# A change to a kernel

A Trainium2 kernel in Tile. Each change is traced through the code before it is run; then its result is given, and at the end why.

## The inputs

From the reference program:

~~~python
D_MODEL = 1024
BATCH = 1
SEQ = 256
DEPTH = 2
CHUNK = 64
Q_BLOCK = 128
EPS = 1e-6
MAX_OFFSET = 4096
HG_HEADS = 4
HG_DK = 128
HG_DV = 128
HG_WIDTH = HG_HEADS * HG_DV
MLA_HEADS = 8
MLA_NOPE = 64
MLA_ROPE = 32
MLA_V = 64
MLA_Q_LORA = 384
MLA_KV_LORA = 256
MLA_DQK = MLA_NOPE + MLA_ROPE
MLA_WIDTH = MLA_HEADS * MLA_V
ROPE_BASE = 10000.0
N_EXPERTS = 16
N_GROUPS = 4
EXPERTS_PER_GROUP = N_EXPERTS // N_GROUPS
TOPK_GROUPS = 1
TOP_K = 2
D_EXPERT = 512
IN_SIZES = (HG_HEADS * HG_DK,
            HG_HEADS * HG_DK,
            HG_HEADS * HG_DV,
            HG_WIDTH,
            MLA_Q_LORA,
            MLA_KV_LORA,
            MLA_ROPE,
            2 * D_MODEL)
IN_COLS = int(sum(IN_SIZES))
IN_SPLITS = tuple(int(v) for v in np.cumsum(IN_SIZES)[:-1])
GRID_W = 64
CTX_LEN = 256
N_MIXERS = 4
BLOCK = 128
WINDOW = 128
WIN_HEADS = 16
WIN_KV = 4
WIN_HD = 64
AX_HEADS = 8
AX_KV = 2
AX_HD = 128
ML_HEADS = 4
ML_DK = 128
ML_DV = 256
ML_CHUNK = 128
D_FF = 2816
def setup_inputs(seed=0):
    out = dict(first_inputs(seed))
    for name, value in second_inputs(seed + 1).items():
        if name != "x":
            out[name + "_2"] = value
    return out
def setup_inputs(seed=0):
    import zlib
    import numpy as np
    out = dict(_drawn_inputs(seed))
    spreads = {}
    factors = {'norm1_g': 3.889,
     'hg_lb_logits': 3.277,
     'hg_norm_g': 3.274,
     'q_norm_g': 3.676,
     'kv_norm_g': 5.863,
     'win_q_norm_2': 8.0,
     'win_k_norm_2': 8.0,
     'win_sink_2': 8.0}
    for name, (base, spread) in spreads.items():
        noise = np.random.default_rng([zlib.crc32(name.encode()), seed]).standard_normal(out[name].shape)
        drawn = base * np.exp(spread * noise) if base else spread * noise
        out[name] = jnp.asarray(drawn.astype(out[name].dtype))
    for name, factor in factors.items():
        out[name] = (out[name] * factor).astype(out[name].dtype)
    return out
~~~

## The kernel

This version passes the check below. Parts that the changes do not touch are left out, as marked.

~~~python
from contextlib import ExitStack, contextmanager, nullcontext
import numpy as np
import concourse.bass as bass
import concourse.tile as tile
from concourse import mybir
from concourse._compat import with_exitstack
F32 = mybir.dt.float32
F32R = mybir.dt.float32r
BF = mybir.dt.bfloat16
I32 = mybir.dt.int32
AF = mybir.ActivationFunctionType
OP = mybir.AluOpType
# ... lines 13 to 15 left out
T = 256
KD = D // 128
EPS = 1e-6
NE = 16
SL = 64
# ... lines 21 to 30 left out
def _tables(which):
# ... lines 32 to 34 left out
    def put(name, a):
# ... lines 36 to 38 left out
        at = sum(x.shape[1] for x in parts)
        _CONST_PARTS[name] = (at, a.shape[1])
# ... lines 41 to 58 left out
    put("slots", np.broadcast_to(np.arange(SL), (128, SL)))
# ... lines 60 to 81 left out
class Obj:
    pass
@with_exitstack
def tile_kernel(ctx, tc, A, out, dbg=None, stop=None):
    nc = tc.nc
    uid = [0]
    def nm(p="t"):
        uid[0] += 1
        return f"{p}_{uid[0]}"
    def pool(name, bufs=1, space=None, es=ctx):
        kw = dict(name=name, bufs=bufs)
        if space is not None:
            kw["space"] = space
        return es.enter_context(tc.tile_pool(reuse_waits="tile", **kw))
# ... lines 96 to 99 left out
    ring = pool("ring", bufs=6)
    def ctile(shape, dt=F32, name=None):
        n = name or nm("c")
        return const.tile(shape, dt, name=n, tag=n)
    V, S, G, PE = nc.vector, nc.scalar, nc.gpsimd, nc.tensor
# ... lines 105 to 116 left out
    def widen(es, n):
        ext = pool(nm("ringx"), n, es=es)
        rings.extend([ext] * n)
        es.callback(lambda: [rings.remove(ext) for _ in range(n)])
# ... lines 121 to 125 left out
    cst = ctile([128, _TABLES["tables"].shape[1]], name="cst")
# ... lines 127 to 141 left out
    def stage_rows(i, st, queue):
        at = 0
        for name, r in _ROWS[i]:
# ... lines 145 to 148 left out
            else:
                a = A[name]
                pat = {1: "(n p) -> n p", 2: "l (n p) -> (l n) p", 3: "l k (n p) -> (l k n) p"}[len(a.shape)]
# ... lines 152 to 155 left out
    tp = pool("trig", 1, es=tp_es)
# ... lines 157 to 160 left out
    nc.scalar.dma_start(posi, A["positions"][0:1, :].to_broadcast([128, T]))
    rbias = ctile([128, NE], name="rbias")
    sink = ctile([128, 16], name="sink")
    wrt = ctile([128, KD, 2 * NE], name="wrt")
    wnorm = ctile([128, 2], name="wnorm")
    def later_rows():
        nc.sync.dma_start(rbias, A["router_bias"][None, :].to_broadcast([128, NE]))
        nc.sync.dma_start(sink, A["win_sink_2"].to_broadcast([128, 16]))
# ... lines 169 to 174 left out
    ones = ctile([128, 128], name="ones")
    V.memset(ones, 1.0)
    epsc = ctile([128, 1], name="epsc")
    V.memset(epsc, EPS)
    onec = ctile([128, 1], name="onec")
    V.memset(onec, 1.0)
    xT = ctile([128, KD, T], name="xT")
    cols = ctile([128, ncol], name="cols")
    cact = ctile([128, 24], name="cact")
# ... lines 184 to 204 left out
    crep = [ctile([128, KD, 31 + SLOTS], name=f"crep{b}") for b in range(2)]
# ... lines 206 to 216 left out
    sg24 = ctile([128, 24], name="sg24")
# ... lines 218 to 221 left out
    for t in range(2):
        for g in range(2):
# ... lines 224 to 226 left out
            evac(xT[:, 4 * g:4 * g + 4, 128 * t:128 * t + 128], ps.rearrange("p (k t) -> p k t", k=4))
    put_cols(par, 1, first[1])
    par_es.close()
    cosp = ctile([128, T], name="cosp")
    sinp = ctile([128, T], name="sinp")
    with tp_es:
# ... lines 233 to 238 left out
        V.tensor_scalar(n_, n_, 12582912.0, None, op0=OP.add)
        V.tensor_scalar(n_, n_, 12582912.0, None, op0=OP.subtract)
        c1 = 6.28125
        c2 = float(np.float32(2 * np.pi - c1).view(np.int32) & np.int32(-4096)) if False else float(
            np.array(np.array(2 * np.pi - c1, np.float32).view(np.int32) & np.int32(-8192), np.int32).view(np.float32))
        c3 = float(2 * np.pi - c1 - c2)
        cur = ang
        for cc in (c1, c2, c3):
            V.scalar_tensor_tensor(r_, n_, -cc, cur, op0=OP.mult, op1=OP.add)
            cur = r_
        pi = float(np.float32(3.1415925))
        V.tensor_scalar(r_, r_, pi, -pi, op0=OP.min, op1=OP.max)
        S.activation(sinp, r_, AF.Sin)
        V.scalar_tensor_tensor(n_, r_, -1.0, r_, op0=OP.mult, op1=OP.max)
        V.tensor_scalar(n_, n_, -1.0, float(np.pi / 2), op0=OP.mult, op1=OP.add)
        S.activation(cosp, n_, AF.Sin)
# ... lines 255 to 262 stand in the diff
    V.tensor_copy(identb, ident)
    chunkb = ctile([128, 128], BF, name="chunkb")
    V.memset(chunkb, 0.0)
    V.memset(chunkb[0:64, 64:128], NEG)
    exp_ln_tables()
    lb = ctile([128, 2, 4], name="lb")
    lg = colr("hg_lb_logits", 0, 8).rearrange("p (l h) -> p l h", l=2)
    lbt = ctile([128, 4, 4], name="lbt")
    V.tensor_tensor(lbt[:, 0], lg[:, 0], lg[:, 1], OP.max)
    for l in range(2):
        V.tensor_tensor(lbt[:, 1 + l], lg[:, l], lbt[:, 0], OP.subtract)
        S.activation(lbt[:, 1 + l], lbt[:, 1 + l], AF.Exp)
    V.tensor_tensor(lbt[:, 3], lbt[:, 1], lbt[:, 2], OP.add)
# ... lines 276 to 280 left out
    def ada_init(key):
        m = Obj()
        m.t = ctile([128, 2, 48], name=f"mod{key}")
        mods[key] = m
        return m
    def ada_group(key, js, P, sp):
# ... lines 287 to 293 left out
        for i in range(n):
            for s in range(2):
                for g in range(4):
                    PE.matmul(ps[32 * g:32 * g + 32], crep[blk][:, 4 * s + g, SLOTS - 1 - i:SLOTS + 31 - i], w[i][s][:, g],
                              start=(i + s == 0), stop=(i == n - 1 and s == 1), skip_group_check=True)
# ... lines 299 to 309 left out
        done.update((key, j) for j in js)
    def mod(key, part, k, v=0):
        assert (key, 2 * part + k // 4) in done
        return mods[key].t[:, v, 8 * part + k:8 * part + k + 1]
    def gain(key, part, gname, goff, name, v=0, t=None, half=None):
        hs = range(2) if half is None else (half,)
        assert {(key, 2 * part + h) for h in hs} <= done
        if t is None:
            t = ctile([128, KD], name=name)
# ... lines 319 to 322 left out
    def rstd_of(sumps, n, dst):
        S.activation(dst, sumps, AF.Ln, scale=1.0 / n, bias=epsc[:dst.shape[0]])
# ... lines 325 to 330 left out
    def norm_stats(x, pp, sp, also):
        ps = pp.tile([128, 512], F32, name=nm("ps"), tag="ps")
        for k in range(KD):
            sq = sp.tile([128, T], F32, name=nm("sq"), tag="sq")
            after_square(S.activation(sq, x[:, k], AF.Square))
            also(k)
            PE.matmul(ps[:, :T], ones, sq, start=(k == 0), stop=(k == KD - 1))
        r = sp.tile([128, T], F32, name=nm("rs"), tag="rs", bufs=1)
# ... lines 339 to 343 left out
    def norm_split(x, gn, sh, pp, sp, w, hh=None, hl=None, before=None, late=None):
        if late is not None:
            r = norm_stats(x, pp, sp, lambda k: None)
            for k in range(KD):
                V.tensor_tensor(w[k], x[:, k], r, OP.mult)
            for half, gn in late():
                for k in range(4 * half, 4 * half + 4):
                    if k % 2:
                        S.activation(w[k], w[k], AF.Identity, scale=gn[:, k:k + 1], bias=sh(k))
                    else:
                        V.tensor_scalar(w[k], w[k], gn[:, k:k + 1], sh(k), op0=OP.mult, op1=OP.add)
                    split_to(hh[:, k], hl[:, k], w[k])
            return
        if before is None:
            r = norm_stats(x, pp, sp, lambda k: V.tensor_scalar(w[k], x[:, k], gn[:, k:k + 1], None, op0=OP.mult))
        else:
            ps = pp.tile([128, 2, T], F32, name=nm("ps"), tag="ps")
            for k in range(KD):
                sq = sp.tile([128, 2, T], F32, name=nm("sq"), tag="sq")
                after_square(S.activation(sq[:, 0], x[:, k], AF.Square))
                V.tensor_scalar(x[:, k], x[:, k], before[:, k:k + 1], None, op0=OP.mult)
                S.activation(sq[:, 1], x[:, k], AF.Square)
                PE.matmul(ps.rearrange("p a b -> p (a b)"), ones, sq.rearrange("p a b -> p (a b)"), start=(k == 0), stop=(k == KD - 1))
                V.tensor_scalar(w[k], x[:, k], gn[:, k:k + 1], None, op0=OP.mult)
            r1 = sp.tile([128, T], F32, name=nm("r1"), tag="r1", bufs=1)
            r = sp.tile([128, T], F32, name=nm("rs"), tag="rs", bufs=1)
            rstd_of(ps[:, 0], D, r1)
            V.tensor_tensor(r, r1, r1, OP.mult)
            V.tensor_tensor(r, r, ps[:, 1], OP.mult)
            rstd_of(r, D, r)
            V.tensor_tensor(r, r, r1, OP.mult)
        for k in range(KD):
            (G if k % 4 == 3 else V).tensor_tensor(w[k], w[k], r, OP.mult)
            if hh is None:
                S.activation(w[k], w[k], AF.Identity, bias=sh(k))
            else:
                S.activation(hh[:, k], w[k], AF.Identity, bias=sh(k))
                V.scalar_tensor_tensor(hl[:, k], w[k], sh(k), hh[:, k].bitcast(F32), op0=OP.add, op1=OP.subtract)
        if before is not None:
            for k in range(KD):
                V.tensor_tensor(x[:, k], x[:, k], r1, OP.mult)
    def pair(hlp, shape):
        n = int(np.prod(shape))
        assert n <= 1024
        r = []
        for p in ("hi", "lo"):
            t = hlp.tile([128, 1024], F32R, name=nm(p), tag="hl")[:, :n]
            if len(shape) > 1:
                names = "abcd"[:len(shape)]
                t = t.rearrange("p (%s) -> p %s" % (" ".join(names), " ".join(names)), **dict(zip(names, shape)))
# ... lines 394 to 408 left out
    def mm3(ps, wh, wl, ah, al, start, stop):
        PE.matmul(ps, wh, ah, start=start, stop=False, skip_group_check=True)
        PE.matmul(ps, wh, al, start=False, stop=False, skip_group_check=True)
        PE.matmul(ps, wl, ah, start=False, stop=stop, skip_group_check=True)
    def dense2(pp, ws, a, kc, k0=0, tag="mm"):
        ps = pp.tile([128, 2, T], F32, name=nm("mm"), tag=tag)
        for k in range(kc):
            for b, (wh, wl) in enumerate(ws):
                n = wh.shape[2]
# ... lines 418 to 434 left out
    def token_mix(l):
        key = (0, l)
        with ExitStack() as es:
            sp_ = pool("tms", 1, es=es)
            half = pool("half", HALVES, es=es)
            hp = pool("h", 1, es=es)
            hlp = pool("hl", 8, es=es)
            bufs = {"t1": 6, "z": 6, "t2": 4, "ad": 1, "mk": 1, "at": 2, "st3": 2, "kpe": 1, "rq": 1, "tb": 1, "sm": 4}
            class SP:
                def tile(self, shape, dt, name=None, tag=None, bufs=None, bufs_=bufs):
                    tag = {"sq": "t1", "rs": "t1", "adas": "ad", "s2": "t2", "p": "t2", "pT": "t2", "adar": "sm"}.get(tag, tag)
                    return sp_.tile(shape, dt, name=name, tag=tag, bufs=bufs_[tag])
            sp = SP()
            pp = pool("tmp", 1, PSUM, es)
            def H(shape=(128, 2, T), dt=F32):
                return half.tile(list(shape), dt, name=nm("half"), tag="half")
            class PP:
                def tile(self, shape, dt, name=None, tag=None):
                    return pp.tile(shape, dt, name=name, tag=tag, bufs={"ps": 1, "ad": 1, "mm": 3, "lv": 2, "o": 1}[tag])
            P = PP()
            cst1 = hp.tile([128, _TABLES["tables1"].shape[1]], F32, name="cst1")
# ... lines 456 to 460 left out
            def bc2(x):
                return x[:, None, :].to_broadcast([x.shape[0], 2, T])
# ... lines 463 to 470 left out
            def first_mods():
                del todo[:4]
                t = ctile([128, KD], name="gn1_0")
# ... lines 474 to 484 left out
            norm_split(xT, None if l == 0 else gn1(), lambda k: mod(key, 0, k), P, sp, [wt[k // 2][:, k % 2] for k in range(KD)], hh, hl,
# ... lines 486 to 517 left out
            def query(s):
# ... lines 519 to 522 left out
                sq = H()
                sigmoid_(sq, r.q)
                V.scalar_tensor_tensor(r.q, r.q, float(128 ** -0.5), sq, op0=OP.mult, op1=OP.mult)
# ... lines 526 to 531 left out
                V.tensor_tensor(kd.rearrange("p h (c t) -> p (h c) t", t=64), bl,
                                bl[:, :, 63:64].to_broadcast([128, 8, 64]), OP.subtract)
# ... lines 534 to 557 left out
            def states(s):
# ... lines 559 to 568 left out
                for i in range(2):
                    for c in range(3):
                        rw = slice(64 * (c % 2), 64 * (c % 2) + 64)
                        PE.matmul(at_[c % 2][:, 2 * (c // 2) + i], kdt[rw, c // 2, i], r.vt[rw, c // 2, 128 * i:128 * i + 128],
                                  start=(i == 0 and c < 2), stop=(i == 1), skip_group_check=True)
# ... lines 574 to 578 left out
            def decays(s):
                r = R[s]
                r.Z = []
                for m in (2, 4, 8, 16, 32, 64):
# ... lines 583 to 585 left out
                    (G if m in (4, 16, 64) else V).tensor_tensor(zb, bb, bb[:, :, mh - 1:mh].to_broadcast([128, n, m]), OP.subtract)
# ... lines 587 to 592 left out
            def recur(s):
                r = R[s]
                po = P.tile([128, 2, T], F32, name=nm("o"), tag="o")
                for i in range(2):
                    for t in range(2):
                        ts = slice(128 * t, 128 * t + 128)
                        mk = sp.tile([128, 7, 128], F32, name=nm("mk"), tag="mk")
                        for j0, j1 in ((0, 4), (4, 7)):
                            ps = P.tile([128, 4, 128], F32, name=nm("lv"), tag="lv")
                            for j in range(j0, j1):
                                a_, b_ = (r.Z[j][:, i, ts], r.Z[j][:, i, ts]) if j < 6 else (r.kk[:, i, ts], r.q[:, i, ts])
                                PE.matmul(ps[:, j - j0], a_, b_, start=(j == j0), stop=(j == j1 - 1), skip_group_check=True)
# ... lines 605 to 608 left out
                        PE.matmul(o[:, ts], r.vt[:, t, 128 * i:128 * i + 128], at, start=(t == 0 and i == 0), stop=False, skip_group_check=True)
                        for c in (2 * t, 2 * t + 1):
                            if c:
                                cs = slice(64 * c, 64 * c + 64)
                                PE.matmul(o[:, cs], r.st[:, i, c - 1] if c < 3 else r.st3[:, i], r.qi[:, i, cs], start=False, stop=False,
                                          skip_group_check=True)
# ... lines 615 to 627 left out
            def latent(ps, e, g):
                s_ = sp.tile([128, T], F32, name=nm("sq"), tag="sq")
# ... lines 630 to 643 left out
            def rope_key():
# ... lines 645 to 659 left out
                for j in range(5):
                    PE.matmul(pq[:, j // 3], ones, squares[j], start=(j == 0), stop=(j in (2, 4)), skip_group_check=True)
# ... lines 662 to 682 left out
            def keys_values():
                raw = load_w(A["w_kv_up"][l], 0, 2, 0, 1024)
                rv = raw.rearrange("p k (h d) -> p k h d", h=8)
                for s in range(2):
# ... lines 687 to 692 left out
                    for b in range(2):
                        kx = M.kx[2 * s + b] = H()
                        for r in (64, 96):
                            S.copy(kx[r:r + 32], M.kpe[r:r + 32, None, :].to_broadcast([32, 2, T]))
# ... lines 697 to 717 left out
            def attend():
                for hb in range(4):
# ... lines 720 to 722 left out
                    for e in range(2):
# ... lines 724 to 726 left out
                        for t, sl in tiles:
                            PE.matmul(ps[:, sl], M.qx[hb][:, e, 128 * t:128 * t + 128], M.kx[hb][:, e, :128 * (t + 1)],
                                      start=(t == 0), stop=False, skip_group_check=True)
                            PE.matmul(ps[:, sl.stop - 128:sl.stop], identb, chunkb, start=False, stop=True, skip_group_check=True)
# ... lines 731 to 740 left out
                    for e in range(2):
# ... lines 742 to 748 left out
                        PE.matmul(o, M.vt[0][:, 64 * hd:64 * hd + 64], pT[:, 0:256], start=True, stop=False, skip_group_check=True)
                        PE.matmul(o[:, 128:256], M.vt[1][:, 64 * hd:64 * hd + 64], pT[:, 256:384], start=False, stop=True,
                                  skip_group_check=True)
# ... lines 752 to 755 left out
            def branch_gate(n, j):
                ps = proj(2720 + 1024 * j, n, (V, G))
                x_ = sig[n, j] = H()
                V.tensor_scalar(x_, ps, CLAMP, None, op0=OP.max)
                sigmoid_(x_, x_)
# ... lines 761 to 796 left out
                V.tensor_tensor(sig[n, 0], sig[n, 0], sig[n, 1], OP.add)
                ada(f"m{n}")
                mg_h.append(H(dt=F32R))
                mg_l.append(H(dt=F32R))
                split_act(mg_h[n], mg_l[n], sig[n, 0])
            mga = (lambda k: mg_h[k // 2][:, k % 2]), (lambda k: mg_l[k // 2][:, k % 2])
            for n in range(4):
                ps = dense2(P, split_w(load_w(A["w_out"][l], 0, 8, 256 * n, 256), hlp, 8), mga, 8)
                for e in range(2):
                    V.scalar_tensor_tensor(xT[:, 2 * n + e], ps[:, e], mod(key, 2, 2 * n + e), xT[:, 2 * n + e], op0=OP.mult, op1=OP.add)
                ada(f"o{n}")
        dump(f"x_tm{l}", xT)
# ... lines 809 to 815 stand in the diff
            def ps_(tag="gu", shape=(128, 512)):
                return pp.tile(list(shape), F32, name=nm("ps"), tag=tag, bufs={"gu": 2, "t": 1, "y": 1, "yT": 1}[tag])
            class PP:
# ... lines 819 to 833 stand in the diff
                PE.transpose(lgt[:, 128 * t:128 * t + 128], lgs[:, 128 * t:128 * t + 128], ident)
            rt = mp.tile([128, 9, 2, NE], F32, name="rt")
            sc_, bi, mb, oh1, oh2, tmp, msk, cmb, pos = (rt[:, i] for i in range(9))
            V.tensor_reduce(sc_, lgt[:, 0:T].rearrange("p (t g e) -> p t e g", t=2, g=4)[:, :, 0:NE], axis=AX.X, op=OP.add)
            V.tensor_scalar(sc_, sc_, CLAMP, None, op0=OP.max)
            sigmoid_(sc_, sc_)
            V.tensor_tensor(bi, sc_, rbias[:, None, :].to_broadcast([128, 2, NE]), OP.add)
            b4 = bi.rearrange("p t (g e) -> p (t g) e", e=4)
            gt = mp.tile([128, 9, 8], F32, name="gt")
            V.tensor_tensor(gt[:, 0], b4[:, :, 0], b4[:, :, 1], OP.max)
            V.tensor_tensor(gt[:, 1], b4[:, :, 0], b4[:, :, 1], OP.min)
            V.tensor_tensor(gt[:, 2], b4[:, :, 2], b4[:, :, 3], OP.max)
# ... lines 846 to 853 left out
            mx = mp.tile([128, 4, 2], F32, name="mx")
            def bc(x, n):
                return x[:, :, None].to_broadcast([128, 2, n])
            def first_max(dst, v, wt, n):
                V.tensor_reduce(mx[:, 0], v, axis=AX.X, op=OP.max)
                V.tensor_tensor(dst, v, bc(mx[:, 0], n), OP.is_equal)
                V.tensor_tensor(dst, dst, wt[:, None, :].to_broadcast([128, 2, n]), OP.mult)
# ... lines 861 to 863 left out
            gme = gm[:, :, :, None].to_broadcast([128, 2, 4, 4])
# ... lines 865 to 867 left out
            V.tensor_tensor(m4, m4, gt[:, 8].rearrange("p (t g) -> p t g", t=2)[:, :, :, None].to_broadcast([128, 2, 4, 4]), OP.add)
# ... lines 869 to 877 left out
            mkb = mp.tile([128, 2, NE], BF, name="mkb")
            V.tensor_copy(mkb, msk)
            pc = ps_("t")
            PE.matmul(pc[:, 0:16], trib, mkb[:, 0], start=True, stop=True, skip_group_check=True)
            PE.matmul(pc[:, 16:32], onesb, mkb[:, 0], start=False, stop=False, skip_group_check=True)
            PE.matmul(pc[:, 16:32], trib, mkb[:, 1], start=False, stop=True, skip_group_check=True)
            PE.matmul(pc[:, 32:48], onesb, mkb[:, 0], start=False, stop=False, skip_group_check=True)
            PE.matmul(pc[:, 32:48], onesb, mkb[:, 1], start=False, stop=True, skip_group_check=True)
            cnt = mp.tile([1, NE], I32, name="cnt")
# ... lines 887 to 889 left out
            ht = [mp.tile([128, 2, D], F32R, name=f"ht{i}") for i in range(2)]
            slots = C("slots")
            for t in range(2):
                for g in range(2):
                    ps = ps_("gu")
                    for k in range(4):
                        PE.transpose(ps[:, 128 * k:128 * k + 128], hf[:, 4 * g + k, 128 * t:128 * t + 128], ident)
# ... lines 897 to 899 left out
            def gather(dst, cols_):
                for k0 in range(0, KD, 2):
                    ps = ps_("gu")
                    for k in range(k0, k0 + 2):
                        for t in range(2):
                            for i in range(2):
                                PE.matmul(ps[:, (k - k0) * T:(k - k0) * T + T], ht[i][:, t, 128 * k:128 * k + 128], cols_(t),
                                          start=(k == k0 and t == 0 and i == 0), stop=(t == 1 and i == 1), skip_group_check=True)
                    evac(dst[:, k0:k0 + 2], ps.rearrange("p (k n) -> p k n", n=T))
            def scatter_tab(pg, es_, wc, tabs, tag="t"):
                m = len(es_)
                n = m * SL
                pw = sp.tile([128, 2, 2 * SL], F32, name=nm("pw"), tag="pw", bufs=1)
                ps = ps_(tag)
                for t in range(2):
                    V.tensor_tensor(pw[:, t, :n].rearrange("p (e s) -> p e s", e=m), pg(t).bitcast(F32).rearrange("p (e s) -> p e s", e=m),
                                    cmb[:, t, es_[0]:es_[0] + m, None].to_broadcast([128, m, SL]), OP.mult)
                    PE.transpose(ps[:n, 128 * t:128 * t + 128], pw[:, t, :n], ident)
                j = sp.tile([128, T], BF, name=nm("jk"), tag="jk", bufs=1)
                S.activation(j[:n], ps[:n, :T], AF.Copy, accum_out=wc[:n])
                for i, (pt, w) in enumerate(tabs):
                    for r in (0, 64):
                        V.tensor_scalar(pt[r:r + 64], ps[SL * i:SL * i + SL, :T], 0.0, None, op0=OP.is_gt)
# ... lines 923 to 930 stand in the diff
                    m = PE.matmul(ps[64:128], xg[:, k, off:off + SL], wu[k // 4][:, k % 4], start=(k == 0), stop=(k == KD - 1), skip_group_check=True)
                return m
            def gate_up_few(ps, xg, off, wg, wu, ks=range(KD)):
                for k in ks:
                    for i, w in enumerate((wg, wu)):
                        for c in range(2):
                            r = 64 * i + 32 * c
                            m = PE.matmul(ps[r:r + 32, 0:256], xg[:, k, off:off + SL // 2], w[k // 4][:, k % 4, 256 * c:256 * c + 256],
                                          start=(k == 0), stop=(k == KD - 1), skip_group_check=True)
                return m
            def swiglu(ps, tag):
                n = ps.shape[1]
                x_ = sp.tile([128, 512], F32, name=nm("gx"), tag=tag, bufs=1)[64:128, 0:n]
                S.activation(x_, ps[0:64], AF.Silu)
                V.tensor_tensor(x_, x_, ps[64:128], OP.mult)
                return x_
            def turn(x_, he):
                pt = ps_("t")
                for j in range(4):
                    PE.transpose(pt[:, SL * j:SL * j + SL], x_[:, 128 * j:128 * j + 128], ident[64:128, 64:128])
                V.tensor_copy(he, pt[:, :4 * SL].rearrange("p (j s) -> p j s", j=4))
            def turn_few(x_, he):
                V.memset(he[:, :, SL // 2:], 0.0)
                pt = ps_("t")
                for j in range(2):
                    PE.transpose(pt[:, SL * j:SL * j + SL], x_[:, 128 * j:128 * j + 128], ident[64:128, 64:128])
                V.tensor_copy(he[:, :, 0:SL // 2].rearrange("p (c j) s -> p j c s", c=2),
                              pt[:, :2 * SL].rearrange("p (j c s) -> p j c s", j=2, c=2))
            def down(he, wd, w, y, tag):
                py = ps_(tag)
                for j in range(4):
                    PE.matmul(py[0:64], he[:, j], wd[j // 2][:, j % 2, 0:512], start=(j == 0), stop=(j == 3), skip_group_check=True)
                    m = PE.matmul(py[64:128], he[:, j], wd[j // 2][:, j % 2, 512:1024], start=(j == 0), stop=(j == 3), skip_group_check=True)
                    if j == 1:
                        yield m.ins
                S.activation(y[0], py, AF.Copy, scale=w)
                V.scalar_tensor_tensor(y[1], py, w, y[0].bitcast(F32), op0=OP.mult, op1=OP.subtract)
                yield m.ins
# ... lines 969 to 971 left out
            def scatter(y, pt):
                for i in range(2):
                    for k in range(4):
                        for h in range(2):
                            r = slice(64 * h, 64 * h + 64)
                            PE.matmul(yT[:, 4 * h + k], y[i][r, 128 * k:128 * k + 128], pt[r], start=False, stop=False, skip_group_check=True)
            def beyond(e, w, level):
                at = SL if level == 1 else SL * level - SL // 2
                po = sp.tile([128, 2], F32, name=nm("po"), tag="po", bufs=1)
                pg = sp.tile([128, 2, 2 * SL], F32R, name=nm("pg"), tag="pgo", bufs=1)
                for t in range(2):
                    V.tensor_scalar(po[:, t:t + 1], pos[:, t, e:e + 1], float(-at), None, op0=OP.add)
                    for h in range(2):
                        V.tensor_scalar(pg[:, t, SL * h:SL * h + SL], slots, po[:, t:t + 1], None, op0=OP.is_equal)
                xr = sp.tile([128, 512], F32, name=nm("xr"), tag="gxo", bufs=1)
                for h in range(2):
                    ps = ps_("y" if h else "gu")
                    for t in range(2):
                        for i in range(2):
                            PE.matmul(ps, pg[:, t], ht[i][:, t, 512 * h:512 * h + 512], start=(t == 0 and i == 0),
                                      stop=(t == 1 and i == 1), skip_group_check=True)
# ... lines 993 to 997 left out
                xo = sp.tile([128, KD, SL], F32, name=nm("xo"), tag="xo", bufs=1)
                evac(xo.rearrange("p (h j) s -> p j h s", h=2), ps.rearrange("p (j h s) -> p j h s", j=4, h=2))
                ptl = sp.tile([128, T], F32R, name=nm("pto"), tag="pto", bufs=1)
                wc = sp.tile([128, 2], F32, name=nm("wc"), tag="wc", bufs=1)
                scatter_tab(lambda t: pg[:, t, 0:SL], [e], wc[:, 0:1], [(ptl, wc[:, 1:2])])
# ... lines 1003 to 1005 left out
                x_ = swiglu(ps[:, 0:256 if level == 1 else 512], "gxo")
                yield m.ins
                he = sp.tile([128, 4, SL], F32, name=nm("heo"), tag="heo", bufs=1)
                (turn_few if level == 1 else turn)(x_, he)
                y = [sp.tile([128, 512], F32R, name=nm("yo"), tag=f"yo{i}", bufs=1) for i in range(2)]
                for m in down(he, w[2], wc[:, 1:2], y, "gu"):
                    pass
                yield m
                scatter(y, ptl)
                if at + SL < T:
                    with tc.If(counts[e % 4] > (at + SL // 2 if level == 1 else at + SL)):
                        run(beyond(e, w, level + 1))
            order = [(e, j, i) for e in range(NE) for j in range(2) for i in range(2 if j else 4)]
            wts = {}
            nld = [0]
            def load_ahead(n):
                while n and order:
                    e, j, i = order.pop(0)
                    nld[0] += 1
                    q = nc.gpsimd if nld[0] > 16 and nld[0] % 2 else None
                    w = load_w(A["w_down"][l, e], 256 * i, 2, 0, 1024, q) if j else load_w(A["w_up" if i % 2 else "w_gate"][l, e], 512 * (i // 2), 4, 0, 512, q)
# ... lines 1027 to 1045 stand in the diff
                    gather(xg, lambda t: PG[:, t])
                load_ahead(6 if e else 16)
# ... lines 1048 to 1055 stand in the diff
                        scatter_tab(lambda t: PG[:, t, SL * (e % 4):SL * (e % 4) + 2 * SL], [e, e + 1], wc, [tabs[e], tabs[e + 1]], "gu")
                def gated(ks=range(KD), ps=None):
                    ps = ps or ps_("gu")
                    gate_up(ps, xg, SL * (e % 4), w[0], w[1], ks)
                    return swiglu(ps, "gx") if KD - 1 in ks else ps
                with tc.If(counts[e % 4] > SL // 2) as many:
                    with tc.If(counts[e % 4] > SL) as longer:
                        more = beyond(e, w, 1)
                        ps = gated(range(4))
                        next(more)
                        x_ = gated(range(4, KD), ps)
# ... lines 1067 to 1073 stand in the diff
                            next(now)
                        with tc.issue_after(next(more)):
                            run(now)
                        run(more)
                    with longer.Else():
# ... lines 1079 to 1085 stand in the diff
                    gate_up_few(ps, xg, SL * (e % 4), w[0], w[1])
# ... lines 1087 to 1093 stand in the diff
                V.scalar_tensor_tensor(xT[:, k], yT[:, k], mod(key, 5, k), xT[:, k], op0=OP.mult, op1=OP.add)
        tables_left[0] = True
        dump(f"x_moe{l}", xT)
    def win_attention(l, key):
        with ExitStack() as es:
            hp = pool("wh", 1, es=es)
            hlp = pool("whl", 12, es=es)
            wp = pool("wbig", 1, es=es)
            cst2 = wp.tile([128, _TABLES["tables2"].shape[1]], F32, name="cst2")
            nc.scalar.dma_start(cst2, A["tables2"])
            def C(name):
                a, n = _CONST_PARTS[name]
                return cst2[:, a:a + n]
            bandb = wp.tile([128, 2, 128], BF, name="bandb")
            V.tensor_copy(bandb, C("band").rearrange("p (a b) -> p a b", a=2))
            sp = pool("wsm", 2, es=es)
            pp = pool("wps", 1, PSUM, es)
            class PP:
                def tile(self, shape, dt, name=None, tag=None):
                    tag = {"ad": "ps"}.get(tag, tag)
                    return pp.tile(shape, dt, name=name, tag=tag, bufs={"ps": 3, "mm": 4, "o": 1}[tag])
# ... lines 1115 to 1120 left out
            class Blocks:
                def __init__(self, tag):
                    self.t = [sp.tile([128, 2, T], F32, name=nm(tag), tag=tag, bufs=4) for _ in range(4)]
                def __getitem__(self, at):
                    return self.t[at[1] // 2][:, at[1] % 2]
            gn = gain(key, 1, "norm_mix_2", 8 * l, f"gm_{l}")
            wx = Blocks("pw")
            norm_split(xT, gn, lambda k: mod(key, 0, k), P, sp, [wx[:, k] for k in range(KD)], hh, hl, before=colr("final_g", 0, KD))
            dump("x_first", xT)
# ... lines 1130 to 1139 left out
            norm_split(cT, gc, lambda k: mod(key, 0, k, 1), P, sp, [cT[:, k] for k in range(KD)], ch, cl)
# ... lines 1141 to 1143 left out
            def bc2(x):
                return x[:, None, :].to_broadcast([128, 2, T])
# ... lines 1146 to 1148 left out
            def head_norm(ps, gcol, turn):
# ... lines 1150 to 1153 left out
                if turn:
# ... lines 1155 to 1158 left out
                if turn:
                    b_ = sp.tile([128, 2, T], F32, name=nm("rb"), tag="sq")
# ... lines 1161 to 1171 left out
            for c, (a, th, tl) in enumerate(((h, hh, hl), (hc, ch, cl))):
                ps = dense2(P, wk, a, 8)
                x_ = head_norm(ps, wnorm[:, 1:2], c == 0)
                for p in range(2):
                    ph = slice(64 * p, 64 * p + 64)
                    for d in (p, 1 - p):
                        S.copy(kh[64 * d:64 * d + 64, p:4:2, c], x_[ph])
                    for d in range(2):
                        V.tensor_tensor(kl[64 * d:64 * d + 64, p:4:2, c], x_[ph], kh[ph, p:4:2, c].bitcast(F32), OP.subtract)
                evac(vt[:, 2 * c:2 * c + 2], dense_tok(P, wv, th, tl))
            qs = [x.rearrange("p (a b) t -> p a b t", b=2) for x in (ch, cl)]
            for g in range(2):
                for s in range(2):
                    ps = dense2(P, split_w(load_w(w_qkv, 0, 8, 512 * g + 256 * s, 256), hlp, 8), h, 8)
                    x_ = head_norm(ps, wnorm[:, 0:1], True)
                    for p in range(2):
                        ph, pl = slice(64 * p, 64 * p + 64), slice(64 - 64 * p, 128 - 64 * p)
                        hi = qs[g][ph, 2 * s:2 * s + 2, p]
                        S.copy(hi, x_[ph])
                        V.tensor_tensor(qs[g][pl, 2 * s:2 * s + 2, p], x_[ph], hi.bitcast(F32), OP.subtract)
# ... lines 1192 to 1194 left out
            for u in range(16):
# ... lines 1196 to 1199 left out
                sm = sp.tile([128, 16], F32, name=nm("smw"), tag="smw", bufs=4)
                for e in range(2):
                    qe, pe = qs[hb // 4][:, hb % 4, e, ts], slice(64 * e, 64 * e + 64)
                    PE.matmul(sc[e], qe, kh[:, kv].rearrange("p a b -> p (a b)"), start=True, stop=False, skip_group_check=True)
                    PE.matmul(sc[e], qe[pe], kl[pe, kv].rearrange("p a b -> p (a b)"), start=False, stop=False, skip_group_check=True)
                for e in range(2):
                    PE.matmul(sc[e][:, 128 * (1 - t):128 * (1 - t) + 128], identb, bandb[:, t], start=False, stop=True, skip_group_check=True)
                    V.tensor_reduce(sm[:, e:e + 1], sc[e], axis=AX.X, op=OP.max)
                V.scalar_tensor_tensor(sm[:, 2:4], sm[:, 0:2], -scale, nsink[:, 2 * hb:2 * hb + 2], op0=OP.mult, op1=OP.min)
                p_ = [sp.tile([128, 512], F32, name=nm("pw"), tag="pw", bufs=4) for _ in range(2)]
# ... lines 1210 to 1216 left out
                for e in range(2):
# ... lines 1218 to 1224 left out
                    pT.append(sp.tile([128, 4, 128], F32, name=nm("pTw"), tag="pTw", bufs=4))
# ... lines 1226 to 1230 left out
                for j in range(4):
                    for e in range(2):
                        PE.matmul(po[64 * e:64 * e + 64, 0:128], vt[:, j, 64 * kv:64 * kv + 64], pT[e][:, j], start=(j == 0), stop=(j == 3),
                                  skip_group_check=True)
# ... lines 1235 to 1237 left out
        dump(f"x_mix{l}", xT)
    def residual_dense(w_src, a, key, P, hlp):
        a = act(*a)
        for g in range(2):
            for s in range(2):
                ps = dense2(P, split_w(load_w(w_src, 0, 8, 512 * g + 256 * s, 256), hlp, 8), a, 8)
                for e in range(2):
                    n = 4 * g + 2 * s + e
                    V.scalar_tensor_tensor(xT[:, n], ps[:, e], mod(key, 2, n), xT[:, n], op0=OP.mult, op1=OP.add)
# ... lines 1247 to 1250 left out
    def short_conv(l, key):
        with ExitStack() as es:
            hp = pool("sh", 1, es=es)
            hlp = pool("shl", 8, es=es)
            sp = pool("ssm", 2, es=es)
            pp = pool("sps", 1, PSUM, es)
            class PP:
                def tile(self, shape, dt, name=None, tag=None):
                    tag = {"ad": "ps"}.get(tag, tag)
                    return pp.tile(shape, dt, name=name, tag=tag, bufs={"ps": 2, "mm": 6}[tag])
# ... lines 1261 to 1265 left out
            gn = gain(key, 1, "norm_mix_2", 8 * l, f"gm_{l}")
            wt = [sp.tile([128, 2, T], F32, name=nm("wt"), tag=t) for t in ("y", "y", "d", "d")]
            norm_split(xT, gn, lambda k: mod(key, 0, k), P, sp, [wt[k // 2][:, k % 2] for k in range(KD)], hh, hl)
# ... lines 1269 to 1283 left out
        dump(f"x_mix{l}", xT)
    def conv_ffn(l, key):
        with ExitStack() as es:
            widen(es, 2)
            hp = pool("fh", 1, es=es)
            hlp = pool("fhl", 16, es=es)
            sp = pool("fsm", 2, es=es)
            pp = pool("fps", 1, PSUM, es)
            class PP:
                def tile(self, shape, dt, name=None, tag=None):
                    tag = {"ad": "ps"}.get(tag, tag)
                    return pp.tile(shape, dt, name=name, tag=tag, bufs={"ps": 1, "mm": 3, "yT": 1}[tag])
# ... lines 1296 to 1298 left out
            gn = gain(key, 4, "norm_ffn_2", 8 * l, f"gf_{l}")
            wt = [sp.tile([128, 2, T], F32, name=nm("wt"), tag=t) for t in ("d0", "d0", "d1", "d1")]
            norm_split(xT, gn, lambda k: mod(key, 3, k), P, sp, [wt[k // 2][:, k % 2] for k in range(KD)], hh, hl)
            ada_fill(f"ffn{l}.n", P, sp)
            w_up, w_dn = A["ffn_w_up_2"][l], A["ffn_w_down_2"][l]
            yT = pp.tile([128, KD, T], F32, name=nm("yT"), tag="yT")
            first = [True] * 4
            nb = FF // 128
            def down(g, zh, zl, wd):
                for k in range(2):
                    wdh, wdl = wd[k]
                    last = g + k == nb - 1
                    for n in range(KD):
                        ns = slice(128 * n, 128 * n + 128)
                        mm3(yT[:, n], wdh[:, ns], wdl[:, ns], zh[:, k], zl[:, k], first[n // 2], last)
                        first[n // 2] = False
            pend = None
            for g0 in range(0, nb, 4):
                n4 = min(4, nb - g0)
                for s in range(n4 // 2):
# ... lines 1319 to 1343 left out
                    if pend:
                        down(*pend)
                    pend = (g0 + 2 * s, zh, zl, wd)
                ada_fill(f"ffn{l}.g{g0 // 4}", P, sp)
            down(*pend)
            for n in range(KD):
                V.scalar_tensor_tensor(xT[:, n], yT[:, n], mod(key, 5, n), xT[:, n], op0=OP.mult, op1=OP.add)
        dump(f"x_ffn{l}", xT)
# ... lines 1352 to 1363 left out
    def finish():
        with ExitStack() as es:
            fp = pool("fin", 1, es=es)
            pp = pool("finp", 2, PSUM, es)
            o = fp.tile([128, 2, D], F32, name="o")
            for t in range(2):
                for g in range(2):
                    ps = pp.tile([128, 512], F32, name=nm("ps"), tag="ps")
                    for k in range(4):
                        PE.transpose(ps[:, 128 * k:128 * k + 128], xT[:, 4 * g + k, 128 * t:128 * t + 128], ident)
# ... lines 1374 to 1387 left out
        key = (1, l)
# ... lines 1389 to 1400 left out
def kernel(**inputs):
# ... lines 1402 to 1405 left out
    for name in _INS + list(_TABLES):
        a = _TABLES[name] if name in _TABLES else np.ascontiguousarray(inputs[name])
        arrays[f"in_{name}_dram"] = a
        aps[name] = nc.dram_tensor(f"in_{name}_dram", a.shape, mybir.dt.from_np(a.dtype), kind="ExternalInput").ap()
# ... lines 1410 to 1414 left out
~~~

## The check

Each version is built for the chip and then run in the instruction-level simulator with its race detector on. The run must end, and the outputs must be finite and agree with the reference within bounds. A version can fail by a data race, a semaphore race, a deadlock, NaN or inf, wrong values, a read of memory that it has not written, or a refusal by the build. The simulator fills memory that was never written with NaN and refuses most reads of bytes that still belong to an earlier tile. Tile gives a tile its slot at its first write; tiles of one tag take their slots in the order in which the code first writes them, while other ready work may be reordered; a deadlock over slots is found when the kernel is built. The race detector takes semaphore waits and drains, with what follows from them, as order. Queue order serves between TensorE's matmuls and transposes, except in the row-tile case below; on another engine it does not order a compute instruction's write after an earlier compute instruction's read, whatever the distance. It also counts as data races, when nothing orders them, two engines on one PSUM bank and 32-partition quadrant, reads included; two matmuls from different row tiles of one tiling mode into one bank and quadrant; and two Pool instructions in which different Q7 cores both read or both write the same 16 partitions, the cores being counted from each operand's start partition. A wait on an engine's compute instruction covers its earlier compute instructions. Most reads of SBUF or PSUM bytes last written under another tensor's name are refused, padding included.

## Change 1, to the kernel above

~~~diff
--- before.py
+++ after.py
@@ -255,8 +255,6 @@
         V.tensor_scalar(sinp, sinp, C("ropesign"), None, op0=OP.mult)
     trib = ctile([128, 128], BF, name="trib")
     V.tensor_copy(trib, C("tri"))
-    zerob = ctile([128, 512], BF, name="zerob")
-    V.memset(zerob, 0.0)
     onesb = ctile([128, 128], BF, name="onesb")
     V.memset(onesb, 1.0)
     identb = ctile([128, 128], BF, name="identb")
@@ -809,7 +807,7 @@
     def moe(l):
         key = (0, l)
         with ExitStack() as es:
-            widen(es, 10)
+            widen(es, 11)
             mp = pool("moe", 1, es=es)
             sp = pool("moes", 2, es=es)
             pp = pool("moep", 1, PSUM, es)
@@ -819,15 +817,23 @@
                 def tile(self, shape, dt, name=None, tag=None):
                     return ps_("gu")
             P = PP()
+            class SP:
+                n = 0
+                def tile(self, shape, dt, name=None, tag=None, bufs=None):
+                    if tag == "sq":
+                        self.n += 1
+                        return sp.tile([128, 512], F32, name=name, tag=("gx", "gxo")[self.n % 2], bufs=1)[:, 0:T]
+                    return sp.tile([128, 4, SL], F32, name=name, tag="heo", bufs=1).rearrange("p a b -> p (a b)")
+            sn = SP()
             hf = mp.tile([128, KD, T], F32, name="hf", tag="b8", bufs=1)
             gn = gain(key, 4, "norm2_g", 8 * l, f"gn2_{l}")
-            norm_split(xT, gn, lambda k: mod(key, 3, k), P, sp, [hf[:, k] for k in range(KD)])
+            norm_split(xT, gn, lambda k: mod(key, 3, k), P, sn, [hf[:, k] for k in range(KD)])
             dump(f"hf{l}", hf)
             lgp = ps_("t")
             for k in range(KD):
                 g = k % 4
                 PE.matmul(lgp[32 * g:32 * g + 32, 0:T], wrt[:, k], hf[:, k], start=(k < 4), stop=(k >= 4), skip_group_check=True)
-            lgs = sp.tile([128, T], F32, name=nm("lgs"), tag="sq")
+            lgs = sn.tile([128, T], F32, name=nm("lgs"), tag="sq")
             S.copy(lgs, lgp[:, 0:T])
             lgt = ps_("t")
             for t in range(2):
@@ -923,8 +929,9 @@
                         V.tensor_copy(w[r:r + 64], wc[SL * i:SL * i + SL])
             yT = ps_("yT", (128, KD, T))
             for i in range(4):
-                PE.matmul(yT[:, 2 * i:2 * i + 2].rearrange("p a b -> p (a b)"), zerob[:, 0:128], zerob, start=True, stop=False,
-                          skip_group_check=True)
+                zero = chunkb[64:128]
+                PE.matmul(yT[:, 2 * i:2 * i + 2].rearrange("p a (b c) -> p (a b) c", c=128), zero, zero[:, None, :].to_broadcast([64, 4, 128]),
+                          start=True, stop=False, skip_group_check=True)
             def gate_up(ps, xg, off, wg, wu, ks=range(KD)):
                 for k in ks:
                     PE.matmul(ps[0:64], xg[:, k, off:off + SL], wg[k // 4][:, k % 4], start=(k == 0), stop=(k == KD - 1), skip_group_check=True)
@@ -1027,19 +1034,19 @@
                     wts.setdefault((e, j), []).append(w)
                     n -= 1
             tabs = {}
-            hes = [mp.tile([128, 4, SL], F32, name=f"he{i}") for i in range(2)]
+            he_ = mp.tile([128, 4, SL], F32, name="he")
             y_ = [mp.tile([128, 512], F32R, name=f"y{i}") for i in range(2)]
             def place(i):
                 if i >= 0:
                     scatter(y_, tabs[i][0])
             def outputs(i):
-                return down(hes[i % 2], wts[i, 1], tabs[i][1], y_, "y")
+                return down(he_, wts[i, 1], tabs[i][1], y_, "y")
             for e in range(NE):
                 g = e // 4
                 if e % 4 == 0:
                     _, counts = nc.values_load_multi_w_load_instructions(cnt[0:1, e:e + 4], min_val=0, max_val=T)
                     xg = mp.tile([128, KD, 4 * SL], F32, name=nm("xg"), tag="b8", bufs=1)
-                    PG = mp.tile([128, 2, 4 * SL], F32R, name=nm("PG"), tag="PG", bufs=2)
+                    PG = mp.tile([128, 2, 4 * SL], F32R, name=nm("PG"), tag="PG", bufs=1)
                     for t in range(2):
                         V.tensor_tensor(PG[:, t].rearrange("p (e s) -> p e s", s=SL), slots[:, None, :].to_broadcast([128, 4, SL]),
                                         pos[:, t, e:e + 4, None].to_broadcast([128, 4, SL]), OP.is_equal)
@@ -1048,8 +1055,8 @@
                 w = (wts[e, 0][0::2], wts[e, 0][1::2], wts[e, 1])
                 if e % 2 == 0:
                     for i in (e, e + 1):
-                        tabs[i] = (mp.tile([128, T], F32R, name=nm("PT"), tag="PT", bufs=4),
-                                   sp.tile([128, 1], F32, name=nm("w2"), tag="w2", bufs=4))
+                        tabs[i] = (mp.tile([128, T], F32R, name=nm("PT"), tag="PT", bufs=3),
+                                   sp.tile([128, 1], F32, name=nm("w2"), tag="w2", bufs=3))
                 def lists():
                     if e % 2 == 0:
                         wc = sp.tile([128, 1], F32, name=nm("wp"), tag="wp")
@@ -1067,7 +1074,7 @@
                         next(more)
                         place(e - 1)
                         m = next(more)
-                        turn(x_, hes[e % 2])
+                        turn(x_, he_)
                         lists()
                         now = outputs(e)
                         with tc.issue_after(m):
@@ -1079,7 +1086,7 @@
                         x_ = gated()
                         lists()
                         place(e - 1)
-                        turn(x_, hes[e % 2])
+                        turn(x_, he_)
                         run(outputs(e))
                 with many.Else():
                     ps = ps_("gu")
@@ -1087,7 +1094,7 @@
                     x_ = swiglu(ps[:, 0:256], "gx")
                     lists()
                     place(e - 1)
-                    turn_few(x_, hes[e % 2])
+                    turn_few(x_, he_)
                     run(outputs(e))
             place(NE - 1)
             for k in range(KD):
~~~

### Trace

1. Hunks in order.
 - `zerob` (bf16, 128x512, 1 KiB per partition) and its memset go.
 - `widen(es, 10)` becomes 11, one more ring slot inside `moe`.
 - A local `SP` sends `sq` tiles alternately to tags `gxo` and `gx`, and everything else (`rs`) to `heo`. `norm_split` and `lgs` use it.
 - The zeroing of `yT` (four PSUM banks) now uses `chunkb[64:128]` for both operands, K=64.
 - `hes[0..1]` becomes a single `he_`.
 - `PG` goes from 2 buffers to 1, and `PT` and `w2` from 4 to 3.
 - The three `turn` calls and `outputs` take `he_`.

2. Is `chunkb[64:128]` really zero? `V.memset(chunkb, 0.0)` is followed by `V.memset(chunkb[0:64, 64:128], NEG)`. Only rows 0 to 63 receive NEG, so rows 64 to 127 are zero in all 128 columns. It is a constant written in setup under its own name, so it is never unwritten. The printed use of `zerob` is the one replaced; the unprinted lines cannot be searched.

3. Are the shapes legal? The stationary operand is [64,128]. The moving operand is [64,1,128] broadcast to [64,4,128], 512 columns with a zero middle step. `yT[:, 2i:2i+2]` is [128,2,256], and `p a (b c) -> p (a b) c` gives [128,4,128]: 2 KiB, one bank. Both operands are bf16 and start at partition 64, which is a legal row position. With `start=True` the whole bank's bits are cleared, then set on all 512 columns. `scatter` with `start=False` then adds onto 0, as it needs to.

4. K=64 at partition 64 makes the zero matmul a row tile. Does it meet another row tile in the same bank? `scatter` runs h=0 from rows 0:64 into `yT[:, 0..3]` (banks 0 and 1) and h=1 from rows 64:128 into `yT[:, 4..7]` (banks 2 and 3). Banks 0 and 1 therefore see row tile 64 from the zeroing and row tile 0 from `scatter`, in one tiling mode. The Trainium skill's PSUM page says such writes must not overlap, and queue order does not serve here. An order through semaphores is needed.

5. That order can be followed. The first `scatter` is `place(0)` at e=1, or the one in `beyond(0, ...)`. Each reads `y[0]`, written by `S.activation(y[0], py, ...)`, which waits on the `down` matmuls. Those come after the zeroing on the TensorE queue: the zeroing precedes every expert `If`, and an `If` is scheduled as one unit. ScalarE's wait on `down` covers the earlier zero matmuls, and TensorE then waits for ScalarE's `y`. So zeroing, `down`, `y`, `scatter` is a chain of waits. The same holds for the next layer.

6. What about earlier writes to those physical banks, under the token mixer's tiles? Its row-tiled matmuls are consumed by VectorE or ScalarE readers before the slot is released, and the zero matmul waits for that release. That wait covers the earlier matmuls as well.

7. The `SP` class. `norm_stats` asks for eight `sq` tiles: n=1 gives `gxo`, n=2 `gx`, and n=8 `gx`. Each is [128,512] cut to [:, 0:256], written by the Square and read over the same 256 columns by `ones @ sq`. Two tags of one buffer alternate like the former two buffers. k=2 reuses k=0's slot after its matmul. `rs` is [128,4,64] flattened to 256 columns, so it matches T. `lgs` is n=9, hence `gxo`, whose last user was k=6. The call's `bufs=1` keyword is accepted.

8. Could a tag be held while it is wanted again? `r` in `heo` is last read by the `w[k] * r` multiplies, long before `beyond` writes `heo`. `gx` and `gxo` are next written by `swiglu` or `xr`, after the `sq` reads and the two `lgs` transposes. `swiglu` writes [64:128, 0:n], and `turn` or `turn_few` reads only those rows and columns, so no stale bytes under an old name are read there. Lines 339 to 343 and 993 to 997 are left out; the printed `norm_stats` shows only `sq` and `rs`.

9. Single `he_`. In iteration e, `turn` or `turn_few` writes it and `outputs(e)` reads it, with `run(...)` exhausted before the iteration ends. In the `longer` branch `now` is started and finished there too. The next write, at e+1, follows all reads of e, and Tile adds the wait. `turn_few` fills columns 32 onward by memset and 0:32 by copy, so `down` reads only written bytes. `issue_after` edges run from `beyond`'s matmuls to `down`'s and point forward in program order, so one buffer closes no cycle.

10. `PG` with one buffer. Group g's `PG` is read by `gather` at e=4g and by `lists()` at e=4g and 4g+2. The next `PG` is first written at e=4g+4, when no old reader remains. The lambdas bind late but are called inside their own iteration. `beyond` uses its own `pg`.

11. `PT` with three. `lists()` at even e writes PT[e] and PT[e+1], and in the Else branches it precedes `place(e - 1)`, so PT[e-1] is still live: exactly three.
 - e=0: PT0 in A, PT1 in B.
 - e=1: `place(0)` frees A.
 - e=2: PT2 in C, PT3 in A, while PT1 in B waits for `place(1)`.
 - e=3: `place(2)` frees C.
 - e=4: PT4 in B, PT5 in C, PT3 still live in A.
 - e=14: PT13 is live, and the other two slots were freed by `place(11)` at e=12 and `place(12)` at e=13. The final `place(15)` reads PT15.
 
 No write needs a slot whose release lies behind it. `w2[i]` is last read by `outputs(i)` in iteration i, so at most two are live.

12. Space. One more ring slot is 8 KiB if the slot holds 2x1024 fp32, as `load_w(..., 2, 0, 1024)` implies. Freed bytes: `zerob` 1024, two `sq` 2048, `rs` 1024, one `he` 1024, one `PG` 2048, one `PT` 1024: 8192, plus a `w2`. Growth is nil or slightly negative.

13. The seventeen-slot ring: 16 loads at e=0, then 6 per expert. At e=1, loads 17 to 22 reuse at most loads 1 to 5 of expert 0, already consumed. At e=2, loads 23 to 28 reuse loads 6 to 11, of experts 0 and 1. No load waits on a later consumer.

14. Weighing: every reduced buffer count equals or exceeds its live count, and the memory trade balances. The riskiest new access is the row-tiled zeroing of banks 0 and 1 against `scatter` from row tile 0. `S.activation(y[0], py, AF.Copy, scale=w)` closes it by making the order pass through a wait. What remains open is unprinted use of `zerob` or of the replaced pool. The forecast is a pass.

Verdict before the run: it passes the check (chance of passing: 84 in 100).

### Result

The version passed the check.

## Why change 1 passed

A near version was refused by the build:

~~~text
ValueError: Not enough space for pool "moes" with 17.71875 kb per partition, max_allocated=0 in MemoryType.SB. There was 14.59375 kb per partition left
  Pool allocated at kernel.py:95
  line 1412, in kernel: tile_kernel(tc, aps, o)
~~~

From that version to this one:

~~~diff
--- before.py
+++ after.py
@@ -256,6 +256,4 @@
     trib = ctile([128, 128], BF, name="trib")
     V.tensor_copy(trib, C("tri"))
-    zerob = ctile([128, 512], BF, name="zerob")
-    V.memset(zerob, 0.0)
     onesb = ctile([128, 128], BF, name="onesb")
     V.memset(onesb, 1.0)
@@ -820,7 +818,15 @@
                     return ps_("gu")
             P = PP()
+            class SP:
+                n = 0
+                def tile(self, shape, dt, name=None, tag=None, bufs=None):
+                    if tag == "sq":
+                        self.n += 1
+                        return sp.tile([128, 512], F32, name=name, tag=("gx", "gxo")[self.n % 2], bufs=1)[:, 0:T]
+                    return sp.tile([128, 4, SL], F32, name=name, tag="heo", bufs=1).rearrange("p a b -> p (a b)")
+            sn = SP()
             hf = mp.tile([128, KD, T], F32, name="hf", tag="b8", bufs=1)
             gn = gain(key, 4, "norm2_g", 8 * l, f"gn2_{l}")
-            norm_split(xT, gn, lambda k: mod(key, 3, k), P, sp, [hf[:, k] for k in range(KD)])
+            norm_split(xT, gn, lambda k: mod(key, 3, k), P, sn, [hf[:, k] for k in range(KD)])
             dump(f"hf{l}", hf)
             lgp = ps_("t")
@@ -828,5 +834,5 @@
                 g = k % 4
                 PE.matmul(lgp[32 * g:32 * g + 32, 0:T], wrt[:, k], hf[:, k], start=(k < 4), stop=(k >= 4), skip_group_check=True)
-            lgs = sp.tile([128, T], F32, name=nm("lgs"), tag="sq")
+            lgs = sn.tile([128, T], F32, name=nm("lgs"), tag="sq")
             S.copy(lgs, lgp[:, 0:T])
             lgt = ps_("t")
@@ -924,6 +930,7 @@
             yT = ps_("yT", (128, KD, T))
             for i in range(4):
-                PE.matmul(yT[:, 2 * i:2 * i + 2].rearrange("p a b -> p (a b)"), zerob[:, 0:128], zerob, start=True, stop=False,
-                          skip_group_check=True)
+                zero = chunkb[64:128]
+                PE.matmul(yT[:, 2 * i:2 * i + 2].rearrange("p a (b c) -> p (a b) c", c=128), zero, zero[:, None, :].to_broadcast([64, 4, 128]),
+                          start=True, stop=False, skip_group_check=True)
             def gate_up(ps, xg, off, wg, wu, ks=range(KD)):
                 for k in ks:
~~~

The place where this could most easily have broken is SBUF space inside `moe`. The build's message for the near version gives the deciding rule: pool `moes` wanted 17.71875 KiB per partition with 14.59375 left, a shortage of 3.125 KiB.

The differing lines win back 4 KiB, computed from the printed shapes:
- Sending `sq` to `gx` and `gxo` drops two [128,256] fp32 buffers (2 KiB).
- Sending `rs` to `heo` drops one more (1 KiB). `swiglu` and `beyond` allocate those three tags anyway.
- Removing `zerob` leaves 1 KiB more for the pool.

So `moes` needs about 14.71875 KiB and about 15.59375 is left, a margin of 0.875 KiB. Without the `zerob` removal it would still fall 0.125 KiB short (not run).

The removal needs another zero source. `V.memset(chunkb[0:64, 64:128], NEG)` leaves rows 64 to 127 zero, which `zero = chunkb[64:128]` reads. That makes the zeroing a matmul of row tile 64, while `scatter` writes banks 0 and 1 of `yT` from row tile 0. The Trainium skill's PSUM page says two row tiles must not write one bank at once. `S.activation(y[0], py, AF.Copy, scale=w)` stands between them: it waits on TensorE's `down`, and `scatter` waits on `y`.

On a chip. No chip run of this version is shown, and a pass in the simulator leaves that open.

The trace in hindsight. The forecast was right. Step 12 decided the space question: its freed bytes recount to 1024 + 2048 + 1024 + 1024 + 2048 + 1024 = 8192, against one 8 KiB ring slot. It showed that the sum does not grow, but not how little room there was; the near version's message supplies that. Step 14 ranked the row-tile order as the riskiest point, and steps 4 and 5 close it soundly.

Steps 12 and 13 rest on `load_w`, whose body is left out, for slot size and rotation, and step 8 names left-out lines of `norm_stats` and `beyond`. The pass settles, for the simulator, the open doubt about another use of `zerob` or of the replaced pool.

To carry over. When a change adds a large buffer and pays for it by sharing tags and dropping a constant, add the bytes of every saving, since each may be needed. When the replacement operand covers fewer partitions, check that a wait or an explicit drain separates its row tile from the other row tiles of the same tiling mode writing that PSUM bank and quadrant.
